# A change to a kernel

A Trainium2 kernel in Tile. Each change is traced through the code before it is run; then its result is given, and at the end why.

## The inputs

From the reference program:

~~~python
D_MODEL = 1024
BATCH = 1
SEQ = 1024
DEPTH = 2
CTX_LEN = 256
GRID_W = 64
N_EVEN = (DEPTH + 1) // 2
N_ODD = DEPTH // 2
A_GROUPS = 4
A_GROUP_DIM = 128
A_WIDTH = A_GROUPS * A_GROUP_DIM
A_CHUNK = 128
B_HEADS = 4
B_HEAD_DIM = 128
B_WIDTH = B_HEADS * B_HEAD_DIM
B_CONV = 3
GDN_CHUNK = 64
AB_SPLITS = (A_WIDTH, 2 * A_WIDTH, 2 * A_WIDTH + 3 * B_WIDTH, 2 * A_WIDTH + 4 * B_WIDTH,
             2 * A_WIDTH + 4 * B_WIDTH + 2 * B_HEADS)
AB_IN = 2 * A_WIDTH + 4 * B_WIDTH + 4 * B_HEADS
AB_MIX = A_WIDTH + B_WIDTH
C_HEADS = 8
C_NOPE = 128
C_ROPE = 64
C_VDIM = 128
C_Q_LORA = 384
C_KV_LORA = 256
C_IN = C_Q_LORA + C_KV_LORA + C_ROPE
Q_BLOCK = 128
ROPE_THETA = 10000.0
D_FF = 2816
FFN_CONV = 3
EPS = 1e-6
kernel_name = 'hybrid_gmlp_gdn_mla_convffn_prefix'
~~~

The reference program's inputs, by name, type and shape:

~~~text
x: float32 [1, 1024, 1024]
c: float32 [1, 1024]
ctx: float32 [1, 256, 1024]
c_ctx: float32 [1024]
ada_w: float32 [2, 1024, 6144]
ada_b: float32 [2, 6144]
norm1_g: float32 [2, 1024]
norm2_g: float32 [2, 1024]
ab_w_in: float32 [1, 1024, 3088]
a_ln_g: float32 [1, 512]
a_ln_b: float32 [1, 512]
a_ws: float32 [1, 4, 128, 128]
a_bs: float32 [1, 4, 128]
b_conv_w: float32 [1, 3, 1536]
b_a_log: float32 [1, 2, 4]
b_dt_bias: float32 [1, 2, 4]
b_norm_g: float32 [1, 128]
ab_w_out: float32 [1, 1024, 1024]
mla_w_in: float32 [1, 1024, 704]
mla_q_norm_g: float32 [1, 384]
mla_kv_norm_g: float32 [1, 256]
mla_w_uq: float32 [1, 384, 1536]
mla_w_ukv: float32 [1, 256, 2048]
mla_w_out: float32 [1, 1024, 1024]
ffn_w_up: float32 [2, 1024, 5632]
ffn_conv_w: float32 [2, 3, 5632]
ffn_w_down: float32 [2, 2816, 1024]
final_g: float32 [1024]
~~~

## The kernel

This version passes the check below. Parts that the changes do not touch are left out, as marked.

~~~python
import math
from contextlib import ExitStack
import concourse.bass as bass
import concourse.tile as tile
from concourse import mybir
F32 = mybir.dt.float32
F32R = mybir.dt.float32r
AF = mybir.ActivationFunctionType
ALU = mybir.AluOpType
AX = mybir.AxisListType
PSUM = bass.MemoryType.PSUM
DRAM = bass.MemoryType.DRAM
P = 128
D = 1024
KD = D // P
SEQ = 1024
CTX = 256
NT = SEQ + CTX
NC = NT // P
# ... lines 20 to 22 left out
NH = 4
CHN = [(0, 256), (256, 512), (768, 512)]
ROUNDS = [[0, 1, 2, 9], [3, 8, 4, 7], [5, 6]]
# ... lines 26 to 28 left out
QLT = 3
KVT = 2
def f(ap):
    return ap.bitcast(F32)
def bc(ap, axis, n):
    a = ap.unsqueeze(axis)
    shape = list(a.shape)
    shape[axis] = n
    return a.broadcast_to(shape)
def drain(*gens):
    for g in gens:
        for _ in g:
            pass
def weave(main, fill, n=1, rest=True):
    for _ in main:
        for _ in range(n):
            next(fill, None)
    if rest:
        drain(fill)
def par(*gens):
    alive = True
    while alive:
        alive = False
        for g, n in gens:
            for _ in range(n):
                if next(g, self_end) is not self_end:
                    alive = True
        yield
# ... lines 57 to 63 stand in the diff
        def get(i):
            if i not in made and i < len(srcs):
                made[i] = self.weights(pool, srcs[i], shape, tag, eng, bufs_raw, bufs)
            return made.get(i)
        return get
    def __init__(self, nc, tc, I, out, dbg=None):
        self.nc, self.tc, self.I, self.out, self.dbg = nc, tc, I, out, dbg or {}
# ... lines 71 to 80 left out
    def dump(self, name, ap):
        if name in self.dbg:
            self.nc.sync.dma_start(self.dbg[name], ap)
    def bank(self, name="b"):
        return self.ps.tile([P, 512], F32, tag="b", name=name)
# ... lines 86 to 93 left out
    def split(self, hi, lo, src, eng):
        self.cast(eng, hi, src)
        self.nc.vector.tensor_tensor(lo, src, f(hi), ALU.subtract)
    def mm3(self, ps, ws, xs, first=True, last=True):
        nc = self.nc
        n = len(ws)
        for i, ((wh, wl), (xh, xl)) in enumerate(zip(ws, xs)):
# ... lines 101 to 103 left out
    def weights(self, pool, src, shape, tag, eng, bufs_raw=2, bufs=2):
        nc = self.nc
        raw = pool.tile(shape, F32, tag=tag + "r", name=tag + "r", bufs=bufs_raw)
# ... lines 107 to 111 left out
    def temps(self, pool, tag="n", nsq=3, nt=2, nr=2):
        def get(name):
            t = {"m": "sq", "t": "sq"}.get(name, name)
            b = {"sq": nsq, "r": nr, "h": nt}.get(t, 1)
            return pool.tile([P, 512], F32, tag=tag + t, name=tag + name, bufs=b)
        return get
    def rnorm(self, tmp, xs, cn, d, res):
        nc = self.nc
        g = min(4, len(xs))
        ps = self.bank("nsum")
        last = {i % g: i for i in range(len(xs))}
        for i, x in enumerate(xs):
            sq = tmp("sq")[:, :cn]
# ... lines 125 to 147 left out
    def affine(self, t, k, gs, sh, hi, lo):
        self.nc.scalar.activation(t, t, AF.Identity, scale=gs[:, k:k + 1], bias=sh[:, k:k + 1])
        self.split(hi, lo, t, "pool")
    def mod_h(self, tmp, xs, cn, gs, sh, h):
        nc = self.nc
        res = []
        yield from self.rnorm(tmp, xs, cn, D, res)
        for k, x in enumerate(xs):
# ... lines 156 to 162 stand in the diff
            ps = self.bank("adat")
            for t in range(4):
                nc.tensor.transpose(ps[:, t * P:(t + 1) * P], m[:, t * P:(t + 1) * P], self.ident)
            md = self.mod[l][:, 4 * u:4 * u + 4, :]
            nc.vector.tensor_reduce(md, ps.rearrange("p (t g r) -> p t r g", t=4, g=4)[:, :, 0:2, :],
                                    axis=AX.X, op=ALU.add)
# ... lines 169 to 175 stand in the diff
                finish(*last)
                last = None
            if t == 0:
                m = self.cp.tile([P, 512], F32, tag="adam", name="adam", bufs=1)
            ps = self.bank("ada")[:, :P]
# ... lines 181 to 200 left out
    def ffn(self, l, hv, xv, segs, cs, first, g2, G, fill=None, tail=None):
# ... lines 202 to 205 left out
        with ExitStack() as es:
            wp = es.enter_context(tc.tile_pool(name="ffw", bufs=2))
# ... lines 208 to 260 left out
                raw = wp.tile([P, D], F32, tag="wur", name="wdr", bufs=3)
# ... lines 262 to 272 left out
            for gi, g in enumerate(groups):
# ... lines 274 to 282 left out
                for ci in g:
                    a = up(ci, first if ci == 0 else cs, pump)
                    if ci == g[-1]:
                        drain(prev)
# ... lines 287 to 291 left out
            if fill is not None:
                drain(fill)
            pend = iter(())
            for c0, cn in cs:
# ... lines 296 to 298 left out
                drain(pend)
# ... lines 300 to 302 left out
            drain(pend)
    def carve(self, sp, n):
        a = sp.tile([P, n], F32, tag="raw", name="ca")
        b = sp.tile([P, n], F32, tag="y0", name="cb")
# ... lines 307 to 309 left out
        def get(name):
            if name in cnt:
                cnt[name] += 1
                return a[:, h[cnt[name] % 2]] if name == "sq" else (b, c)[cnt[name] % 2][:, h[1]]
            return {"pt": c[:, h[0]], "m": a[:, h[0]], "t": a[:, h[1]], "r": b[:, h[0]]}[name]
# ... lines 315 to 317 left out
        for s0, sn, _ in segs:
# ... lines 319 to 323 left out
    def proj(self, w, hh, hl, c0, cn):
        ps = self.bank("proj")[:, :cn]
        self.mm3(ps, [(w[0][:, k, :], w[1][:, k, :]) for k in range(KD)],
                 [(hh[:, k, c0:c0 + cn], hl[:, k, c0:c0 + cn]) for k in range(KD)])
        return ps
    def mixer0(self, l0c, gp):
        nc, tc, I, dr = self.nc, self.tc, self.I, self.dr
        hp = tc.alloc_tile_pool(name="h0", bufs=1)
        hh = hp.tile([P, KD, NT], F32R, name="hh")
        hl = hp.tile([P, KD, NT], F32R, name="hl")
# ... lines 334 to 387 stand in the diff
        xs = []
        for c0, cn in CHN:
            x = xp.tile([P, KD, cn], F32, name=f"x0_{c0}")
            nc.sync.dma_start(x, I["x"][:, :, c0:c0 + cn])
            xs.append(x)
        for x, (c0, cn) in zip(xs, CHN):
            res = []
            drain(self.rnorm(tmps, [x[:, k, :] for k in range(KD)], cn, D, res))
            for k in range(KD):
                (nc.gpsimd if k % 3 == 2 else nc.vector).tensor_tensor(x[:, k, :], x[:, k, :], res[0], ALU.mult)
        drain(ada)
        self.consts()
        self.sh1, self.gs1 = self.modv(0, 0), self.gains(0, 1, self.ng[:, 0])
        for x, (c0, cn) in zip(xs, CHN):
            r = 1 if c0 < CTX else 0
            for k in range(KD):
                self.affine(x[:, k, :], k, self.gs1[:, r, :], self.sh1[:, r, :], hh[:, k, c0:c0 + cn],
# ... lines 405 to 411 stand in the diff
                for k in range(KD):
                    q = k % 4
                    nc.tensor.matmul(ps[32 * q:32 * q + 32, :cn], self.wab[:, k, :], f(h[:, k, c0:c0 + cn]),
# ... lines 415 to 424 stand in the diff
            if n == 0:
                get(i + 1)
            evac(ps, c0, cn)
            yield
    def conv_evac(self, ct, raw, y):
        def evac(ps, c0, cn):
            self.nc.scalar.activation(raw[:, c0:c0 + cn], ps, AF.Copy)
            self.nc.scalar.activation(y[:, c0:c0 + cn], ps, AF.Copy, scale=self.bconv[:, ct, 1:2])
        return evac
    def qk(self, get, i0, sp, hh, hl, kq):
        segs = [(0, CTX, 1), (CTX, SEQ, 0)]
        typ = 1 if i0 == 0 else 0
        y = [kq[:, 1 - typ, hd].rearrange("p c i -> p (c i)") for hd in range(NH)]
        ct = [NH * typ + hd for hd in range(NH)]
        room = lambda: sp.tile([P, NT], F32, tag="raw", name="raw")
        def finish(hd, raw):
            self.conv_taps(y[hd], raw, self.bconv[:, ct[hd], :], segs)
            self.act(y[hd], y[hd], AF.Silu)
        if i0 == 0:
            get(0)
            get(1)
            raws = [room(), room()]
            for c0, cn in CHN:
                for hd in range(2):
                    self.conv_evac(ct[hd], raws[hd], y[hd])(self.proj(get(hd), hh, hl, c0, cn), c0, cn)
                    yield
            get(2)
            for hd in range(2):
                finish(hd, raws[hd])
        for hd in range(2 if i0 == 0 else 0, NH):
            raw = room()
            yield from self.products(get, i0 + hd, hh, hl, self.conv_evac(ct[hd], raw, y[hd]))
            finish(hd, raw)
    def vtiles(self, get, i0, sp, hh, hl):
        segs = [(0, CTX, 1), (CTX, SEQ, 0)]
        tok = iter(())
# ... lines 461 to 477 stand in the diff
                nc.gpsimd.tensor_scalar(g, g, self.bng[:, 0:1], 0.0, op0=ALU.mult, op1=ALU.add)
                nc.sync.dma_start(self.dr["sg"][:, ct, c0:c0 + cn], g)
            yield from self.products(get, i0 + ct, hh, hl, evac)
    def l2norm(self, sp, kq, typ):
        nc, dr = self.nc, self.dr
        def finish(hd, ci, cc, sq):
            n = cc * P
            src = kq[:, 1 - typ, hd, ci:ci + cc, :].rearrange("p c i -> p (c i)")
# ... lines 486 to 490 left out
            nc.vector.tensor_scalar(m, ps, sc, EPS * sc, op0=ALU.mult, op1=ALU.add)
            self.rsqrt(r, m, sq)
            nc.gpsimd.tensor_tensor(src, src, r, ALU.mult)
            if ci == 8:
                nc.sync.dma_start(dr["t4"][:, :, 1 - typ, hd, :].rearrange("c p i -> p c i"), kq[:, 1 - typ, hd])
        pend, tok = None, iter(())
        for hd in range(NH):
# ... lines 498 to 518 stand in the diff
            ps = self.bank("tt")
            for c in range(cc):
                nc.tensor.transpose(ps[:, c * P:(c + 1) * P], src[:, ci + c, :], self.ident)
            t = pool.tile([P, 4, P], F32, tag="tok", name="tok")[:, :cc, :]
            nc.scalar.copy(t.rearrange("p c i -> p (c i)"), ps[:, :cc * P])
            nc.sync.dma_start(dst[ci:ci + cc, :, hd, :].rearrange("c p d -> p c d"), t)
            yield
    def gates(self, sp, gp, ab):
        nc, tc, I = self.nc, self.tc, self.I
# ... lines 528 to 534 left out
        self.act(nz, nz, AF.Ln, bias=1.0)
# ... lines 536 to 555 left out
        ps = self.bank("cum")
# ... lines 557 to 573 left out
        ps = self.bank("gct")
# ... lines 575 to 578 left out
    def gdn_load(self, sp, c):
        nc = self.nc
        rb = sp.tile([P, 8, P], F32, tag="rb", name="rb")
        nc.sync.dma_start(rb, self.gcd[c * 8:(c + 1) * 8, :].partition_broadcast(P))
        kq = sp.tile([P, 2, NH, P], F32, tag="kqc", name="kqc")
        nc.sync.dma_start(kq, self.dr["t4"][c, :, 0:2])
        return rb, kq
    def gdn_chunk(self, sp, c, rb, kq):
        nc, dr = self.nc, self.dr
# ... lines 588 to 613 left out
    def gdn_inv(self, bp, r):
        nc, dr = self.nc, self.dr
        chunks = ROUNDS[r]
        half = 16 * len(chunks)
# ... lines 618 to 626 left out
        nt = bp.tile([P, 32, 32], F32, name="nt", tag="nt")
        x = bp.tile([P, 32, 32], F32, name="xb", tag="xb")
        tmp = bp.tile([P, 256 + 16], F32, name="tmp", tag="tmp")
# ... lines 630 to 647 left out
    def block(t, c, d, b):
        for r, rd in enumerate(ROUNDS):
            if c in rd:
                p0 = d * 16 * len(rd) + rd.index(c) * 16 + b * 4
                return t[r, p0:p0 + 4].rearrange("n m c -> m n c")
    def proj_u(self, get, i0, sp, hh, hl):
        nc = self.nc
        for ct in range(4):
            def evac(ps, c0, cn):
                u = sp.tile([P, 512], F32, tag="u", name="u")[:, :cn]
# ... lines 658 to 670 stand in the diff
            rs = sp.tile([P, 1], F32, tag="rs", name="rs")
            nc.vector.bn_stats(st, v)
            nc.vector.bn_aggr(mv, st)
# ... lines 674 to 688 stand in the diff
        for c in range(NC):
            t0 = c * P
            u = sp.tile([P, 4, P], F32, tag="uu", name="uu")
            nc.sync.dma_start(u, dr["u"][:, :, t0:t0 + P])
# ... lines 693 to 702 stand in the diff
            prev = (c, v, u)
            yield
        mix(*prev)
# ... lines 706 to 712 stand in the diff
            d1 = gp.tile([P, 4, 64], F32, name=f"D1{i}")
            nc.gpsimd.memset(e, 0.0)
            nc.gpsimd.memset(d1, 0.0)
            Es.append(e)
            D1s.append(d1)
        chunk = lambda d, s: s if d == 0 else ((1 - s) if s < 2 else 11 - s)
        hsl = [slice(0, 4), slice(4, 8)]
        T = {}
        def loads(s):
# ... lines 722 to 728 stand in the diff
                    bs = slice(32 * b, 32 * b + 32)
                    nc.sync.dma_start(t["E"][bs, hsl[d], bs], self.block(dr["einv"], c, d, b))
                    if b // 2 == d:
                        nc.sync.dma_start(t["D1"][bs, :, 32 * (b % 2):32 * (b % 2) + 32], self.block(dr["dinv"], c, d, b))
                b = 2 - d
                nc.sync.dma_start(t["d2"][32 * b:32 * b + 32], self.block(dr["dinv"], c, d, b))
                nc.sync.dma_start(t["nm"][:, d], dr["na"][c, :, d, 0])
# ... lines 736 to 741 stand in the diff
            for name, b in (("ke", 1), ("kd", 2), ("qg", 2), ("wt", 1)):
                t[name] = sp.tile([P, 8, P], F32, tag=name, name=name, bufs=b)
            mg = self.merge(sp, t)
            next(mg)
# ... lines 746 to 755 left out
            drain(mg)
            yield
            for d in range(2):
                ps = self.bank("wt")
                for h in range(4):
                    i = 4 * d + h
# ... lines 762 to 769 stand in the diff
            t = T.pop(s)
            cs, E, t4 = t["cs"], t["E"], t["t4"]
            nxt = prep(s + 1) if s + 1 < NC else iter(())
            vn = sp.tile([P, 8, P], F32, tag="vn", name="vn", bufs=1)
            Sn = sp.tile([P, 8, P], F32, tag="S", name="S")
            for d in range(2):
                ps = self.bank("vn")
# ... lines 777 to 783 left out
                if d == 0:
                    drain(outs)
                next(nxt, None)
            for d in range(2):
                ps = self.bank("su")
                for h in range(4):
                    i = 4 * d + h
                    hs = slice(h * P, (h + 1) * P)
# ... lines 792 to 803 stand in the diff
                c = cs[d]
                ps = self.bank("oo")
# ... lines 806 to 811 left out
                if any(chunk(1 - d, q) == c for q in range(s)):
                    nc.vector.tensor_tensor(o[:, :, c, :], pv, o[:, :, c, :], ALU.add)
                    done.append(c)
                else:
                    nc.scalar.activation(o[:, :, c, :], pv, AF.Copy)
                next(nxt, None)
            if s + 2 < NC:
                loads(s + 2)
# ... lines 820 to 827 stand in the diff
        E, D1, d2, nm = t["E"], t["D1"], t["d2"], t["nm"]
        mm = lambda ps, l, r: nc.tensor.matmul(ps, l, r, start=True, stop=True, skip_group_check=True)
# ... lines 830 to 872 left out
    def gdn_out(self, sp, o, chunks):
# ... lines 874 to 876 left out
        for c in chunks:
            sq = sp.tile([P, 512], F32, tag="osq", name="osq")
# ... lines 879 to 883 left out
        for c, sq, sg in sqs:
            r = sp.tile([P, 512], F32, tag="osr", name="osr", bufs=1)
            m = sp.tile([P, 512], F32, tag="osm", name="osm", bufs=1)
            ps = self.bank("on")
            nc.tensor.matmul(ps, self.ones, sq, start=True, stop=True)
            nc.vector.tensor_scalar(m, ps, 1.0 / P, EPS, op0=ALU.mult, op1=ALU.add)
# ... lines 890 to 916 stand in the diff
                nc.vector.scalar_tensor_tensor(out=dst, in0=ps, scalar=g1[:, r, ot:ot + 1], in1=dst,
                                               op0=ALU.mult, op1=ALU.add)
                yield
    def mla_in(self, hh, hl, ckh, ckl, krh, krl, cqh, cql):
        nc, tc, I = self.nc, self.tc, self.I
        with ExitStack() as es:
            rp = es.enter_context(tc.tile_pool(name="r1", bufs=1))
            wp = es.enter_context(tc.tile_pool(name="w1", bufs=2))
            sp = es.enter_context(tc.tile_pool(name="s1", bufs=1))
            tmps = self.temps(sp, nr=1)
# ... lines 927 to 929 left out
            pend = iter(())
            get(0)
            get(1)
            for c0, cn in CHN:
                for t in range(KVT):
                    nc.scalar.copy(ckr[:, t, c0:c0 + cn], self.proj(get(t), hh, hl, c0, cn))
                drain(pend)
                pend = self.sub_norm(tmps, [ckr[:, t, c0:c0 + cn] for t in range(KVT)], cn, 256, self.kvg,
                                     lambda t, c0=c0, cn=cn: (ckh[:, t, c0:c0 + cn], ckl[:, t, c0:c0 + cn]))
                next(pend)
            for t in range(QLT):
                for i, (c0, cn) in enumerate(LAT):
# ... lines 942 to 944 left out
                    drain(pend)
                    if t == QLT - 1:
                        pend = self.sub_norm(tmps, [cqr[:, k, c0:c0 + cn] for k in range(QLT)], cn, 384, self.qg_,
                                             lambda k, c0=c0, cn=cn: (cqh[:, k, c0:c0 + cn], cql[:, k, c0:c0 + cn]))
                        next(pend)
            for c0, cn in CHN:
                ps = self.proj(get(5), hh, hl, c0, cn)
                drain(pend)
# ... lines 953 to 976 left out
        nc, tc, I, dr = self.nc, self.tc, self.I, self.dr
# ... lines 978 to 1007 left out
    def attention(self, ckh, ckl, krh, krl, o, fq, release):
        nc, tc, I, dr = self.nc, self.tc, self.I, self.dr
        NK = NT // P
        NQ = SEQ // P
        wp = tc.alloc_tile_pool(name="wat", bufs=1, side="right")
        kp = tc.alloc_tile_pool(name="kat", bufs=2, side="right")
        hd = {}
# ... lines 1015 to 1030 left out
                vs = [[kp.tile([P, NK, P], F32R, tag=f"v{a}", name=f"v{a}", bufs=3) for a in "hl"] for _ in range(2)]
# ... lines 1032 to 1051 left out
        sp = tc.alloc_tile_pool(name="sat", bufs=2, side="right")
# ... lines 1053 to 1094 left out
        for h in range(AH):
# ... lines 1096 to 1112 left out
            drain(nxt)
# ... lines 1114 to 1118 left out
    def out1(self, o, xa, g1, hA, gs2, sh2):
        nc, tc, I = self.nc, self.tc, self.I
        with ExitStack() as es:
# ... lines 1122 to 1146 left out
            drain(pend)
    def run(self):
        nc, tc, I = self.nc, self.tc, self.I
        with ExitStack() as es:
            self.ps = es.enter_context(tc.tile_pool(name="ps", bufs=8, space=PSUM))
            self.dp = es.enter_context(tc.tile_pool(name="dram", bufs=1, space=DRAM))
            cp = self.cp = es.enter_context(tc.tile_pool(name="const", bufs=1))
            l0c = tc.alloc_tile_pool(name="l0c", bufs=1, side="right")
# ... lines 1155 to 1170 left out
            dr = self.dr = dict(t4=dt("t4", [NC, P, 4, NH, P]), na=dt("na", [NC, P, 2, 2, 4, P]),
                                dinv=dt("dinv", [len(ROUNDS), P, 32, 32]), einv=dt("einv", [len(ROUNDS), P, 32, 32]),
                                sg=dt("sg", [P, 4, NT]), u=dt("u", [P, 4, NT]), ya=dt("ya", [P, 4, NT]),
                                xt=dt("xtd", [P, KD, SEQ]), qn=dt("qn", [AH, P, 2, SEQ]), qr=dt("qrd", [AH, P, SEQ]))
            self.gcd = dt("gcd", [NC * 8, P])
            cst2 = l0c.tile([P, 5, P], F32, name="cst2")
            self.tri = [cst2[:, 0, :], cst2[:, 1, :]]
            self.mask = [cst2[:, 2, :], cst2[:, 3, :]]
            self.sel = cst2[:, 4, :16]
# ... lines 1180 to 1255 stand in the diff
            g1, sh2, gs2, g2 = m1["g1"], m1["sh2"], m1["gs2"], m1["g2"]
            ckp = tc.alloc_tile_pool(name="ck", bufs=1)
            ckh = ckp.tile([P, KVT, NT], F32R, name="ckh")
            ckl = ckp.tile([P, KVT, NT], F32R, name="ckl")
            krh = ckp.tile([P, NT], F32R, name="krh")
            krl = ckp.tile([P, NT], F32R, name="krl")
            cqp = tc.alloc_tile_pool(name="cq", bufs=1)
# ... lines 1263 to 1274 left out
            xap = tc.alloc_tile_pool(name="xa2", bufs=1)
            xa = xap.tile([P, KD, SEQ], F32, name="xa2")
# ... lines 1277 to 1281 left out
            hp = tc.alloc_tile_pool(name="hB", bufs=1, side="right")
            hB = [hp.tile([P, KD, 512], F32R, name=f"hB{i}") for i in range(2)]
            with tc.tile_pool(name="n3", bufs=1) as np_:
                drain(self.mod_h(self.temps(np_), [xa[:, k, 512:] for k in range(KD)], 512, gs2[:, 0, :], sh2[:, 0, :],
                                 lambda k: (hB[0][:, k, :], hB[1][:, k, :])))
            hv = lambda k, c0, cn: tuple(t[:, k, c0 % 512:c0 % 512 + cn] for t in (hB if c0 >= 512 else hA))
            xv = lambda k, c0, cn: xa[:, k, c0:c0 + cn]
# ... lines 1289 to 1299 left out
def _tiles(np, w, kd):
    return w.reshape(kd, P, -1, P).transpose(2, 1, 0, 3)
def _cols(np, v):
    a = v.reshape(v.shape[:-1] + (-1, P))
    return np.moveaxis(a, -1, 0)
def _layout(np, i):
    T = lambda a: a.T.reshape(KD, P, -1).transpose(1, 0, 2)
    o = {}
    o["x"] = np.concatenate([T(i["ctx"][0]), T(i["x"][0])], axis=2)
    o["cc"] = np.stack([i["c"][0], i["c_ctx"]]).reshape(2, KD, P).transpose(2, 1, 0)
    o["ada_w"] = np.stack([_tiles(np, i["ada_w"][l], KD) for l in range(2)])
# ... lines 1311 to 1318 stand in the diff
    o["b_conv"] = _cols(np, i["b_conv_w"][0]).transpose(0, 2, 1)
    o["f_conv"] = _cols(np, i["ffn_conv_w"]).transpose(0, 1, 3, 2)
    o["b_norm_g"] = i["b_norm_g"][0][:, None]
# ... lines 1322 to 1328 stand in the diff
    w = i["mla_w_in"][0]
    kr = w[:, 640:704]
    o["w_in1"] = _tiles(np, np.concatenate([w[:, :640], kr, kr], axis=1), KD)
    o["kv_g"] = _cols(np, i["mla_kv_norm_g"][0])
    o["q_g"] = _cols(np, i["mla_q_norm_g"][0])
    w = i["mla_w_uq"][0].reshape(384, AH, 192)
    o["w_uq"] = _tiles(np, np.concatenate([w[:, :, :128].reshape(384, -1), w[:, :, 128:].reshape(384, -1)], axis=1), QLT)
# ... lines 1336 to 1351 left out
    inv = np.float32(10000.0) ** (-np.arange(16, dtype=np.float32) / np.float32(16))
# ... lines 1353 to 1355 left out
    return {k: np.ascontiguousarray(v, dtype=np.float32) for k, v in o.items()}
def kernel(**inputs):
    import numpy as np
    import concourse.bacc as bacc
    from concourse.bass_utils import run_bass_kernel_spmd
    arrays = _layout(np, {k: np.asarray(v) for k, v in inputs.items()})
# ... lines 1362 to 1368 stand in the diff
~~~

## The check

Each version is built for the chip and then run in the instruction-level simulator with its race detector on. The run must end, and the outputs must be finite and agree with the reference within bounds. A version can fail by a data race, a semaphore race, a deadlock, NaN or inf, wrong values, a read of memory that it has not written, or a refusal by the build. The simulator fills memory that was never written with NaN and refuses most reads of bytes that still belong to an earlier tile. Tile gives a tile its slot at its first write; tiles of one tag take their slots in the order in which the code first writes them, while other ready work may be reordered; a deadlock over slots is found when the kernel is built.

## Change 1, to the kernel above

~~~diff
--- before.py
+++ after.py
@@ -57,7 +57,8 @@
 self_end = object()
 def chain(*gens):
     for g in gens:
-        yield from g
+        for _ in g:
+            yield
 class Kern:
     def stream(self, pool, srcs, shape, tag, eng, bufs_raw=2, bufs=2):
         made = {}
@@ -156,7 +157,7 @@
             t = tmp("h")[:, :cn]
             (nc.gpsimd if k % 3 == 2 else nc.vector).tensor_tensor(t, x, res[0], ALU.mult)
             self.affine(t, k, gs, sh, *h(k))
-    def ada(self, pool, tag, l, tiles):
+    def ada(self, pool, tag, l, tiles, bufs):
         nc = self.nc
         last, m = None, None
         def finish(u, m):
@@ -169,7 +170,11 @@
             nc.vector.tensor_tensor(md, md, bc(self.adab[:, l, 4 * u:4 * u + 4], 2, 2), ALU.add)
         for i in tiles:
             t = i % 4
-            w = pool.tile([P, KD, P], F32, tag=tag, name="adaw", bufs=3)
+            if bufs:
+                w = pool.tile([P, KD, P], F32, tag=tag, name="adaw", bufs=bufs)
+            else:
+                a, b, dt = (("wir", 3, F32), ("wih", 2, F32R), ("wil", 2, F32R))[i % 7 % 3]
+                w = f(pool.tile([P, KD, P], dt, tag=a, name="adaw", bufs=b))
             nc.sync.dma_start(w, self.I["ada_w"][l, i])
             yield
             if last is not None:
@@ -334,54 +339,83 @@
         ab = gp.tile([P, NC, 16], F32, name="ab")
         wp = tc.alloc_tile_pool(name="qkvw", bufs=2)
         with tc.tile_pool(name="x0", bufs=1, side="right") as xp:
-            self.norm0(xp, hh, hl, self.ada(wp, "wir", 0, range(16)))
+            self.norm0(xp, hh, hl, self.ada(wp, "", 0, range(16), 0))
         self.dump("h", hh.bitcast(F32))
-        order = [4, 5, 6, 7, 0, 1, 2, 3] + list(range(8, 20))
+        order = [4, 5, 6, 7, 0, 1, 2, 3, 8, 9, 10, 11, 16, 17, 18, 19, 12, 13, 14, 15]
         get = self.stream(wp, [I["w_t"][ct] for ct in order], [P, KD, P], "wi", "pool", 3)
         kqp = tc.alloc_tile_pool(name="kq", bufs=1, side="right")
         kq = kqp.tile([P, 2, NH, NC, P], F32, name="kq")
-        ada = self.ada(wp, "wir", 0, range(16, 48))
+        ada = self.ada(wp, "wir", 0, range(16, 48), 3)
         with tc.tile_pool(name="qkvs", bufs=2) as sp:
-            weave(self.qk(get, 0, sp, hh, hl, kq), ada, 2, False)
             def side():
-                self.alphabeta(sp, hh, hl, ab)
-                yield
+                for _ in range(5):
+                    yield
+                yield from self.alphabeta(sp, hh, hl, ab)
                 yield from self.gates(sp, gp, ab)
+                for _ in range(3):
+                    yield
                 yield from self.l2norm(sp, kq, 1)
-            weave(self.qk(get, 4, sp, hh, hl, kq), par((ada, 2), (side(), 2)))
-            weave(self.vtiles(get, 8, sp, hh, hl), par((ada, 2), (self.l2norm(sp, kq, 0), 1)))
+                yield from self.l2norm(sp, kq, 0)
+            sd = side()
+            weave(self.qk(get, 0, sp, hh, hl, kq), par((ada, 2), (sd, 1)), 1, False)
+            weave(self.qk(get, 4, sp, hh, hl, kq), par((ada, 2), (sd, 1)), 1, False)
+            weave(self.vtiles(get, 8, sp, hh, hl), par((ada, 2), (sd, 1)))
         self.dump("ab", ab)
         kqp.release()
-        bp = tc.alloc_tile_pool(name="ginv", bufs=1, side="right")
+        bp = tc.alloc_tile_pool(name="ginv", bufs=1)
+        ug = tc.alloc_tile_pool(name="ug", bufs=2)
         invs = [self.gdn_inv(bp, r) for r in range(len(ROUNDS))]
-        rp = tc.alloc_tile_pool(name="wvr", bufs=1, side="right")
-        wvr = rp.tile([P, KD, 512], F32, name="wvr")
         with tc.tile_pool(name="gpre", bufs=2) as sp:
-            nc.sync.dma_start(wvr, I["w_v"])
             def chunks():
-                load = None
-                for r, rd in enumerate(ROUNDS):
-                    for c in rd:
-                        nxt = self.gdn_load(sp, c)
-                        yield
-                        if load is not None:
-                            self.gdn_chunk(sp, *load)
-                            if c == rd[0]:
-                                next(invs[r - 1])
-                            yield
-                        load = (c, *nxt)
-                self.gdn_chunk(sp, *load)
-                next(invs[-1])
-            weave(chain(self.gate(get, 12, sp, hh, hl), self.proj_u(get, 16, sp, hh, hl)), chunks())
-        wp.release()
+                seq = [(r, c) for r, rd in enumerate(ROUNDS) for c in rd]
+                load, done = [self.gdn_load(sp, seq[0][1])], None
+                yield
+                yield
+                for i, (r, c) in enumerate(seq):
+                    if i + 1 < NC:
+                        load.append(self.gdn_load(sp, seq[i + 1][1]))
+                    self.gdn_chunk(sp, c, *load.pop(0))
+                    if done is not None:
+                        next(invs[done])
+                    done = r if c == ROUNDS[r][-1] else None
+                    yield
+                next(invs[done])
+            weave(self.proj_u(get, 12, ug, hh, hl), chunks())
         self.dump("t4", dr["t4"])
         inv = chain(*invs)
-        with tc.tile_pool(name="gmv", bufs=2) as wp:
-            weave(self.spatial(wp, wp, hh, hl, wvr), inv, 1, False)
-        rp.release()
+        with tc.tile_pool(name="gmv", bufs=2) as sp:
+            wv = [sp.tile([P, KD, 512], F32R, name=f"wv{a}", bufs=1) for a in "hl"]
+            weave(self.gate(get, 16, range(2), ug, hh, hl), chain(self.spatial_weights(wp, wv), inv), 1, False)
+            weave(self.spatial(sp, hh, hl, *wv), inv, 1, False)
+        l0c.release()
+        self.wo = tc.alloc_tile_pool(name="wo0", bufs=2, side="right")
+        self.wo_get = self.stream(self.wo, [I["w_out0"][0, ot] for ot in range(KD)], [P, 4, P], "wo", "pool")
+        self.yp = tc.alloc_tile_pool(name="y0", bufs=1, side="right")
+        yh = self.yp.tile([P, 4, NT], F32R, name="yah")
+        yl = self.yp.tile([P, 4, NT], F32R, name="yal")
+        def ya():
+            for c0 in range(0, NT, 256):
+                t = self.yp.tile([P, 4, 256], F32, tag="yr", name="yr", bufs=2)
+                nc.sync.dma_start(t, dr["ya"][:, :, c0:c0 + 256])
+                yield
+                self.split_y(yh[:, :, c0:c0 + 256], yl[:, :, c0:c0 + 256], t)
+            self.wo_get(0)
+        weave(self.gate(get, 16, range(2, 4), ug, hh, hl), par((inv, 2), (ya(), 1)))
+        ug.release()
+        bp.release()
+        wp.release()
         hp.release()
         self.dump("ya", dr["ya"])
-        return inv, bp
+        return yh, yl
+    def split_y(self, yh, yl, src):
+        for k in range(4):
+            self.split(yh[:, k, :], yl[:, k, :], src[:, k, :], "act")
+    def spatial_weights(self, wp, wv):
+        for t in range(4):
+            raw = wp.tile([P, KD, P], F32, tag="wir", name="wvr", bufs=3)
+            self.nc.sync.dma_start(raw, self.I["w_t"][20 + t])
+            self.split(wv[0][:, :, t * P:(t + 1) * P], wv[1][:, :, t * P:(t + 1) * P], raw, "act")
+            yield
     def norm0(self, xp, hh, hl, ada):
         nc, I = self.nc, self.I
         tmps = self.temps(xp)
@@ -405,7 +439,7 @@
                             hl[:, k, c0:c0 + cn])
     def alphabeta(self, sp, hh, hl, ab):
         nc = self.nc
-        abt = sp.tile([P, NT], F32, tag="raw", name="abt")
+        abt = sp.tile([P, NT], F32, tag="abt", name="abt", bufs=1)
         for c0, cn in CHN:
             ps = self.bank("ab")
             for a, h in enumerate((hh, hl)):
@@ -415,10 +449,12 @@
                                      start=a == 0 and k < 4, stop=a == 1 and k >= 4, tile_position=(0, 32 * q),
                                      skip_group_check=True)
             nc.scalar.copy(abt[:, c0:c0 + cn], ps[:, :cn])
+        yield
         ps = self.bank("abt")
         for c in range(NC):
             nc.tensor.matmul(ps[:, c * 16:(c + 1) * 16], abt[:, c * P:(c + 1) * P], self.sel, start=True, stop=True)
         nc.vector.tensor_copy(ab.rearrange("p c r -> p (c r)"), ps[:, :NC * 16])
+        yield
     def products(self, get, i, hh, hl, evac):
         for n, (c0, cn) in enumerate(CHN):
             ps = self.proj(get(i), hh, hl, c0, cn)
@@ -461,17 +497,18 @@
         for hd in range(NH):
             ct = 2 * NH + hd
             raw, y = [sp.tile([P, NT], F32, tag=t, name=t) for t in ("raw", "y")]
-            for _ in self.products(get, i0 + hd, hh, hl, self.conv_evac(ct, raw, y)):
-                next(tok, None)
+            for i, _ in enumerate(self.products(get, i0 + hd, hh, hl, self.conv_evac(ct, raw, y))):
+                if i:
+                    next(tok, None)
                 yield
             drain(tok)
             self.conv_taps(y, raw, self.bconv[:, ct, :], segs)
             self.act(y, y, AF.Silu)
             tok = self.to_tok(sp, y.rearrange("p (c i) -> p c i", c=NC), self.dr["t4"][:, :, 3], hd)
         drain(tok)
-    def gate(self, get, i0, sp, hh, hl):
-        nc = self.nc
-        for ct in range(4):
+    def gate(self, get, i0, cts, sp, hh, hl):
+        nc = self.nc
+        for ct in cts:
             def evac(ps, c0, cn):
                 g = sp.tile([P, 512], F32, tag="u", name="gate")[:, :cn]
                 self.act(g, ps, AF.Silu)
@@ -498,21 +535,22 @@
             for ci, cc in ((0, 4), (4, 4), (8, 2)):
                 sq = sp.tile([P, 512], F32, tag="sq", name="sq")[:, :cc * P]
                 src = kq[:, 1 - typ, hd, ci:ci + cc, :].rearrange("p c i -> p (c i)")
-                nc.gpsimd.tensor_tensor(sq, src, src, ALU.mult)
+                nc.scalar.activation(sq, src, AF.Square)
                 if pend is not None:
                     finish(*pend)
+                    if ci > 0:
+                        next(tok, None)
                     if pend[1] == 8 and typ == 1:
                         drain(tok)
                         tok = self.to_tok(sp, kq[:, 0, pend[0]], dr["t4"][:, :, 2], pend[0])
-                    elif ci > 0:
-                        next(tok, None)
                 pend = (hd, ci, cc, sq)
                 yield
         finish(*pend)
         drain(tok)
         if typ == 1:
             yield
-            drain(self.to_tok(sp, kq[:, 0, NH - 1], dr["t4"][:, :, 2], NH - 1))
+            yield
+            yield from self.to_tok(sp, kq[:, 0, NH - 1], dr["t4"][:, :, 2], NH - 1)
     def to_tok(self, pool, src, dst, hd):
         nc = self.nc
         for ci, cc in ((0, 4), (4, 4), (8, 2)):
@@ -658,13 +696,14 @@
                 nc.scalar.copy(u, ps)
                 nc.sync.dma_start(self.dr["u"][:, ct, c0:c0 + cn], u)
             yield from self.products(get, i0 + ct, hh, hl, evac)
-    def spatial(self, wp, sp, hh, hl, raw):
+    def spatial(self, sp, hh, hl, wv, wl):
         nc, I, dr = self.nc, self.I, self.dr
-        wv = wp.tile([P, KD, 512], F32R, tag="wvh", name="wvh", bufs=1)
-        wl = wp.tile([P, KD, 512], F32R, tag="wvl", name="wvl", bufs=1)
-        for k in range(KD):
-            self.split(wv[:, k, :], wl[:, k, :], raw[:, k, :], "act")
-        yield
+        ps = self.bank("lnb")
+        for g in range(4):
+            nc.tensor.matmul(ps[:, g * P:(g + 1) * P], self.lnb[:, g * P:(g + 1) * P], self.wst[:, g, :],
+                             start=True, stop=True)
+        bias = self.bsb
+        nc.vector.tensor_tensor(bias, ps.rearrange("p (g i) -> p g i", g=4), bias, ALU.add)
         def tail(c, v):
             st = sp.tile([P, 6], F32, tag="st", name="st")
             mv = sp.tile([P, 2], F32, tag="mv", name="mv")
@@ -674,15 +713,15 @@
             nc.vector.tensor_scalar(rs, mv[:, 1:2], EPS, None, op0=ALU.add)
             nc.gpsimd.tensor_tensor(rs, rs, self.mhalf, ALU.pow)
             nc.vector.tensor_scalar(v, v, mv[:, 0:1], rs, op0=ALU.subtract, op1=ALU.mult)
-            nc.gpsimd.tensor_tensor(v, v, self.lng, ALU.mult)
-            nc.gpsimd.tensor_tensor(v, v, self.lnb, ALU.add)
         def mix(c, v, u):
             ps = self.bank("mix")
             for g in range(4):
                 nc.tensor.matmul(ps[:, g * P:(g + 1) * P], v[:, g * P:(g + 1) * P], self.wst[:, g, :],
                                  start=True, stop=True)
             s = sp.tile([P, 4, P], F32, tag="ss", name="ss")
-            nc.vector.tensor_tensor(s, ps.rearrange("p (g i) -> p g i", g=4), self.bsb, ALU.add)
+            for g in range(4):
+                nc.vector.scalar_tensor_tensor(out=s[:, g, :], in0=ps[:, g * P:(g + 1) * P], scalar=self.lng[:, g:g + 1],
+                                               in1=bias[:, g, :], op0=ALU.mult, op1=ALU.add)
             nc.gpsimd.tensor_tensor(u, s, u, ALU.mult)
             nc.sync.dma_start(dr["ya"][:, :, c * P:(c + 1) * P], u)
         prev = None
@@ -693,10 +732,10 @@
             ps = self.bank("av")
             self.mm3(ps, [(hh[:, k, t0:t0 + P], hl[:, k, t0:t0 + P]) for k in range(KD)],
                      [(wv[:, k, :], wl[:, k, :]) for k in range(KD)])
-            yield
             v = sp.tile([P, 512], F32, tag="av", name="av")
             self.act(u, u, AF.Gelu)
             self.act(v, ps, AF.Gelu)
+            yield
             tail(c, v)
             if prev is not None:
                 mix(*prev)
@@ -706,7 +745,7 @@
     def gdn_scan(self, o):
         nc, tc, dr = self.nc, self.tc, self.dr
         gp = tc.alloc_tile_pool(name="scan1", bufs=1)
-        sp = tc.alloc_tile_pool(name="scan", bufs=2)
+        lp = tc.alloc_tile_pool(name="scan2", bufs=2)
         Es, D1s = [], []
         for i in range(2):
             e = gp.tile([P, 8, P], F32, name=f"E{i}")
@@ -722,7 +761,7 @@
             t = T[s] = dict(E=Es[s % 2], D1=D1s[s % 2], cs=[chunk(0, s), chunk(1, s)])
             for name, shape in (("nm", [P, 2, 4, P]), ("at", [P, 2, 4, P]), ("t4", [P, 2, 3, 4, P]), ("rb", [P, 8, P]),
                                 ("d2", [P, 4, 32])):
-                t[name] = sp.tile(shape, F32, tag=name, name=name)
+                t[name] = lp.tile(shape, F32, tag=name, name=name)
             for d in range(2):
                 c = t["cs"][d]
                 for b in range(4):
@@ -736,6 +775,10 @@
                 nc.sync.dma_start(t["t4"][:, d], dr["t4"][c, :, 1:4])
                 nc.sync.dma_start(t["rb"][:, hsl[d], :], self.gcd[c * 8 + 4 * d:c * 8 + 4 * d + 4, :].partition_broadcast(P))
                 nc.sync.dma_start(t["at"][:, d], dr["na"][c, :, d, 1])
+        loads(0)
+        loads(1)
+        yield
+        sp = tc.alloc_tile_pool(name="scan", bufs=2)
         def prep(s):
             t = T[s]
             cs, t4 = t["cs"], t["t4"]
@@ -762,8 +805,6 @@
                     nc.tensor.matmul(ps[:, h * P:(h + 1) * P], t["ke"][:, i, :], t["E"][:, i, :], start=True, stop=True)
                 nc.scalar.activation(t["wt"][:, hsl[d], :].rearrange("p h i -> p (h i)"), ps, AF.Copy, scale=-1.0)
             yield
-        loads(0)
-        loads(1)
         drain(prep(0))
         S, outs = None, iter(())
         for s in range(NC):
@@ -792,12 +833,14 @@
                     nc.tensor.matmul(ps[:, hs], t["kd"][:, i, :], vn[:, i, :], start=True, stop=True)
                 if s == 0:
                     nc.vector.tensor_copy(Sn[:, hsl[d], :].rearrange("p h i -> p (h i)"), ps)
-                else:
+                elif s + 1 < NC:
                     for h in range(4):
                         i = 4 * d + h
                         nc.vector.scalar_tensor_tensor(out=Sn[:, i, :], in0=S[:, i, :],
                                                        scalar=self.ge[:, cs[d], i:i + 1], in1=ps[:, h * P:(h + 1) * P],
                                                        op0=ALU.mult, op1=ALU.add)
+                if s + 2 == NC:
+                    yield
             next(nxt, None)
             done = []
             for d in range(2):
@@ -820,8 +863,10 @@
             outs = self.gdn_out(sp, o, done)
             next(outs, None)
             S = Sn
+        yield
         drain(outs)
         sp.release()
+        lp.release()
         gp.release()
     def merge(self, sp, t):
         nc = self.nc
@@ -890,27 +935,16 @@
             self.rsqrt(r, m, sq)
             nc.vector.tensor_tensor(o[:, :, c, :], o[:, :, c, :], v(r), ALU.mult)
             nc.gpsimd.tensor_tensor(o[:, :, c, :], o[:, :, c, :], sg, ALU.mult)
-    def out0(self, wp, yp, xa, y, half, g1, chunks):
-        nc, I = self.nc, self.I
-        n = sum(cn for _, cn in chunks)
-        yh = yp.tile([P, 4, n], F32R, tag="yh", name="yh")
-        yl = yp.tile([P, 4, n], F32R, tag="yl", name="yl")
-        get = self.stream(wp, [I["w_out0"][half, ot] for ot in range(KD)], [P, 4, P], "wo", "pool", 3)
-        get(0)
-        off, pos = 0, []
-        for c0, cn in chunks:
-            src = y(c0, cn)
-            for k in range(4):
-                self.split(yh[:, k, off:off + cn], yl[:, k, off:off + cn], src[:, k, :], "act")
-            pos.append((c0, cn, off))
-            off += cn
+    def out0(self, get, ys, xa, g1):
+        nc = self.nc
         for ot in range(KD):
             w = get(ot)
-            for n, (c0, cn, off) in enumerate(pos):
+            for n, (c0, yh, yl) in enumerate(ys):
+                cn = yh.shape[2]
                 r = 1 if c0 < CTX else 0
                 ps = self.bank("wo")[:, :cn]
                 self.mm3(ps, [(w[0][:, k, :], w[1][:, k, :]) for k in range(4)],
-                         [(yh[:, k, off:off + cn], yl[:, k, off:off + cn]) for k in range(4)])
+                         [(yh[:, k, :], yl[:, k, :]) for k in range(4)])
                 if n == 0:
                     get(ot + 1)
                 dst = xa[:, ot, c0:c0 + cn]
@@ -1180,76 +1214,88 @@
             self.wab = l0c.tile([P, KD, 32], F32, name="wab")
             self.bconv = l0c.tile([P, 12, 3], F32, name="bconv")
             self.fconv = cp.tile([P, 2, 2 * FT, 3], F32, name="fconv")
-            self.bng = l0c.tile([P, 1], F32, name="bng")
+            self.bng = cp.tile([P, 1], F32, name="bng")
             self.kvg = cp.tile([P, KVT], F32, name="kvg")
             self.qg_ = cp.tile([P, QLT], F32, name="qgain")
             self.gpar = l0c.tile([P, 2, 8], F32, name="gpar")
             self.wst = l0c.tile([P, 4, P], F32, name="wst")
             self.bsb = l0c.tile([P, 4, P], F32, name="bsb")
-            self.lng = l0c.tile([P, 512], F32, name="lng")
+            self.lng = l0c.tile([P, 4], F32, name="lng")
             self.lnb = l0c.tile([P, 512], F32, name="lnb")
             def consts():
                 for t, src in ((self.bconv, I["b_conv"]), (self.bng, I["b_norm_g"]), (cst2, I["cst"][:, 2:7]),
                                (self.wab, I["w_ab"]), (self.gpar, I["gpar"].partition_broadcast(P)),
                                (self.fconv, I["f_conv"]), (self.kvg, I["kv_g"]), (self.qg_, I["q_g"]),
                                (self.wst, I["a_ws"]), (self.bsb, I["a_bs"].partition_broadcast(P)),
-                               (self.lng, I["a_ln"][0].partition_broadcast(P)),
-                               (self.lnb, I["a_ln"][1].partition_broadcast(P))):
+                               (self.lng, I["a_ln_g"]), (self.lnb, I["a_ln_b"].partition_broadcast(P))):
                     nc.sync.dma_start(t, src)
             self.consts = consts
             cseg, lseg = (0, CTX, 1), (CTX, SEQ, 0)
-            inv, bp = self.mixer0(l0c, cp)
+            yah, yal = self.mixer0(l0c, cp)
             g1, sh2, gs2, g2 = self.modv(0, 2), self.modv(0, 3), self.gains(0, 4, ng[:, 1]), self.modv(0, 5)
             xap = tc.alloc_tile_pool(name="xa", bufs=1)
             xa = xap.tile([P, KD, NT], F32, name="xa")
+            for c0, cn in CHN:
+                nc.sync.dma_start(xa[:, :, c0:c0 + cn], I["x"][:, :, c0:c0 + cn])
+            op = tc.alloc_tile_pool(name="yb", bufs=1)
+            o = op.tile([P, NH, NC, P], F32, name="o")
+            yb = o.rearrange("p h c i -> p h (c i)")
+            scan = self.gdn_scan(o)
+            next(scan)
+            drain(self.out0(self.wo_get, [(c0, yah[:, :, c0:c0 + cn], yal[:, :, c0:c0 + cn]) for c0, cn in CHN], xa, g1))
+            self.yp.release()
+            self.wo.release()
+            def half1(pool):
+                def get(c0, cn):
+                    yh = pool.tile([P, 4, cn], F32R, name=f"ybh{c0}", tag=f"ybh{cn}", bufs=512 // cn)
+                    yl = pool.tile([P, 4, cn], F32R, name=f"ybl{c0}", tag=f"ybl{cn}", bufs=512 // cn)
+                    self.split_y(yh, yl, yb[:, :, c0:c0 + cn])
+                    return c0, yh, yl
+                return get
+            wout = lambda pool: self.stream(pool, [I["w_out0"][1, ot] for ot in range(KD)] * 2, [P, 4, P], "wo", "pool")
+            next(scan)
             with ExitStack() as es2:
-                yp = es2.enter_context(tc.tile_pool(name="y0", bufs=1))
-                wp = es2.enter_context(tc.tile_pool(name="wo0", bufs=2))
-                def ya(c0, cn):
-                    t = yp.tile([P, 4, 512], F32, tag="yr", name="yr", bufs=2)[:, :, :cn]
-                    nc.sync.dma_start(t, dr["ya"][:, :, c0:c0 + cn])
-                    nc.sync.dma_start(xa[:, :, c0:c0 + cn], I["x"][:, :, c0:c0 + cn])
-                    return t
-                weave(self.out0(wp, yp, xa, ya, 0, g1, CHN), inv, 1)
-            bp.release()
-            l0c.release()
-            CHB = [[(0, 256), (512, 512)], [(256, 256), (1024, 256)]]
-            with tc.tile_pool(name="yb", bufs=1) as op:
-                o = op.tile([P, NH, NC, P], F32, name="o")
-                self.gdn_scan(o)
-                yb = o.rearrange("p h c i -> p h (c i)")
-                self.dump("yb", yb)
-                hp = tc.alloc_tile_pool(name="h", bufs=1, side="right")
-                hh = hp.tile([P, KD, NT], F32R, name="hh1")
-                hl = hp.tile([P, KD, NT], F32R, name="hl1")
-                hv = lambda k, c0, cn: (hh[:, k, c0:c0 + cn], hl[:, k, c0:c0 + cn])
-                xv = lambda k, c0, cn: xa[:, k, c0:c0 + cn]
-                def norm(tmp, c0, cn, gs, sh):
-                    r = 1 if c0 < CTX else 0
-                    return self.mod_h(tmp, [xv(k, c0, cn) for k in range(KD)], cn, gs[:, r, :], sh[:, r, :],
-                                      lambda k: hv(k, c0, cn))
-                with ExitStack() as es2:
-                    yp = es2.enter_context(tc.tile_pool(name="y0b", bufs=1))
-                    wp = es2.enter_context(tc.tile_pool(name="wo0b", bufs=2))
-                    np_ = es2.enter_context(tc.tile_pool(name="n0b", bufs=1))
-                    tmps = self.temps(np_, nsq=3, nr=1, nt=2)
-                    pend = iter(())
-                    for cl in CHB:
-                        weave(self.out0(wp, yp, xa, lambda c0, cn: yb[:, :, c0:c0 + cn], 1, g1, cl), pend)
-                        pend = chain(*(norm(tmps, c0, cn, gs2, sh2) for c0, cn in cl))
-                    drain(pend)
+                yp = es2.enter_context(tc.tile_pool(name="y0a", bufs=1, side="right"))
+                wp = es2.enter_context(tc.tile_pool(name="wo0a", bufs=2, side="right"))
+                get = wout(wp)
+                get(0)
+                y = half1(yp)(0, CTX)
+                next(scan)
+                drain(self.out0(get, [y], xa, g1))
+                drain(scan)
+            self.dump("yb", yb)
+            CHB = [(0, 256), (512, 512), (256, 256), (1024, 256)]
+            hp = tc.alloc_tile_pool(name="h", bufs=1, side="right")
+            hh = hp.tile([P, KD, NT], F32R, name="hh1")
+            hl = hp.tile([P, KD, NT], F32R, name="hl1")
+            hv = lambda k, c0, cn: (hh[:, k, c0:c0 + cn], hl[:, k, c0:c0 + cn])
+            xv = lambda k, c0, cn: xa[:, k, c0:c0 + cn]
+            def norm(tmp, c0, cn, gs, sh):
+                r = 1 if c0 < CTX else 0
+                return self.mod_h(tmp, [xv(k, c0, cn) for k in range(KD)], cn, gs[:, r, :], sh[:, r, :],
+                                  lambda k: hv(k, c0, cn))
+            with ExitStack() as es2:
+                yp = es2.enter_context(tc.tile_pool(name="y0b", bufs=1))
+                wp = es2.enter_context(tc.tile_pool(name="wo0b", bufs=2))
+                np_ = es2.enter_context(tc.tile_pool(name="n0b", bufs=1))
+                tmps = self.temps(np_, nsq=3, nr=1, nt=2)
+                get, y = wout(wp), half1(yp)
+                weave(self.out0(get, [y(512, 512)], xa, g1), norm(tmps, 0, CTX, gs2, sh2))
+                weave(self.out0(lambda i: get(KD + i), [y(256, 256), y(1024, 256)], xa, g1), norm(tmps, 512, 512, gs2, sh2))
+                drain(norm(tmps, 256, 256, gs2, sh2), norm(tmps, 1024, 256, gs2, sh2))
+            op.release()
             self.dump("x0", xa[:, :, CTX:])
             self.dump("c0", xa[:, :, :CTX])
             m1 = {}
             def ada1():
-                yield from self.ada(self.ffw, "wur", 1, range(48))
+                yield from self.ada(self.ffw, "wur", 1, range(48), 3)
                 m1.update(sh1=self.modv(1, 0), gs1=self.gains(1, 1, ng[:, 2]), g1=self.modv(1, 2), sh2=self.modv(1, 3),
                           gs2=self.gains(1, 4, ng[:, 3]), g2=self.modv(1, 5))
             def tail0(tmp, c0, cn):
                 yield from norm(tmp, c0, cn, m1["gs1"], m1["sh1"])
                 if c0 >= CTX:
                     nc.sync.dma_start(dr["xt"][:, :, c0 - CTX:c0 - CTX + cn], xa[:, :, c0:c0 + cn])
-            self.ffn(0, hv, xv, [cseg, lseg], CHN, CHB[0] + CHB[1], g2, 1, ada1(), tail0)
+            self.ffn(0, hv, xv, [cseg, lseg], CHN, CHB, g2, 1, ada1(), tail0)
             self.dump("x1", xa[:, :, CTX:])
             self.dump("c1", xa[:, :, :CTX])
             xap.release()
@@ -1311,8 +1357,7 @@
     o["ada_b"] = _cols(np, i["ada_b"])
     o["norm_g"] = _cols(np, np.stack([i["norm1_g"][0], i["norm2_g"][0], i["norm1_g"][1], i["norm2_g"][1], i["final_g"]]))
     w = i["ab_w_in"][0]
-    o["w_t"] = _tiles(np, np.concatenate([w[:, 1024:3072], w[:, :512]], axis=1), KD)
-    o["w_v"] = w[:, 512:1024].reshape(KD, P, 512).transpose(1, 0, 2)
+    o["w_t"] = _tiles(np, np.concatenate([w[:, 1024:3072], w[:, :1024]], axis=1), KD)
     wab = np.zeros((D, 32), np.float32)
     wab[:, :16] = w[:, 3072:]
     o["w_ab"] = wab.reshape(KD, P, 32).transpose(1, 0, 2)
@@ -1322,7 +1367,8 @@
     o["gpar"] = np.stack([i["b_a_log"][0].reshape(8), i["b_dt_bias"][0].reshape(8)])
     o["a_ws"] = i["a_ws"][0].transpose(2, 0, 1)
     o["a_bs"] = i["a_bs"][0]
-    o["a_ln"] = np.stack([i["a_ln_g"][0], i["a_ln_b"][0]])
+    o["a_ln_g"] = _cols(np, i["a_ln_g"][0])
+    o["a_ln_b"] = i["a_ln_b"][0]
     o["w_out0"] = np.stack([_tiles(np, i["ab_w_out"][0][h * 512:(h + 1) * 512], 4) for h in range(2)])
     o["w_up"] = np.stack([_tiles(np, i["ffn_w_up"][l], KD) for l in range(2)])
     o["w_down"] = i["ffn_w_down"].reshape(2, FT, P, D)
@@ -1362,7 +1408,7 @@
     nc = bacc.Bacc("TRN2", target_bir_lowering=False, num_devices=1)
     aps = {k: nc.dram_tensor("in_" + k, v.shape, F32, kind="ExternalInput").ap() for k, v in arrays.items()}
     out = nc.dram_tensor("out", (P, KD, SEQ), F32, kind="ExternalOutput").ap()
-    with tile.TileContext(nc) as tc:
+    with tile.TileContext(nc, schedule_with_timeline_sim=True) as tc:
         Kern(nc, tc, aps, out).run()
     r = run_bass_kernel_spmd(nc, [{"in_" + k: v for k, v in arrays.items()}], core_ids=[0])
     return np.ascontiguousarray(r.results[0]["out"].transpose(2, 1, 0).reshape(1, SEQ, D))
~~~

### Trace

1. Hunks in order.
- `chain`: yields None instead of delegating.
- `ada`: new `bufs`; with 0, tiles rotate over tags wir (3, F32), wih, wil (2, F32R), viewed through `f`.
- `mixer0`: `order` permuted; `alphabeta`, `gates` and `l2norm` go into one `side()`; pools `ginv` and `ug` move left; `wv` is filled from `w_t[20+t]`; `gate` is split in two; `l0c.release()` comes earlier; new pools wo0 and y0 on the right.
- `alphabeta`: own tag "abt", two yields. `vtiles`, `l2norm`: `tok` pacing, `Square` on ScalarE.
- `spatial`, `tail`, `mix`: LayerNorm gain and bias folded in after the matmul; `bsb` updated in place.
- `gdn_scan`: becomes a generator; pool `scan2`; last state update skipped.
- `out0`: takes ready `ys`. `run`: `bng` to `cp`, `lng` [P,4], scan interleaved with `out0`.
- `_layout`: `w_t` has 24 tiles, `a_ln` split. `TileContext` gets `schedule_with_timeline_sim=True`.

2. `ada` with `bufs=0`. For i=0..6, `i % 7 % 3` gives 0,1,2,0,1,2,0, which is 3 wir, 2 wih and 2 wil per seven, matching the slots. Each tile is 8·128·4 = 4096 B whichever the dtype. Does the DMA cast? The destination is `f(...)`, an F32 view, and the source is F32, so `nc.sync` does a plain copy. The Trainium skill, "DMA: Bandwidth & Descriptors", ties a cast to a float32r destination, and the bitcast removes that. The reading lines 181 to 200 are left out.

3. Weight indices. `w_t` = `w[:,1024:3072]` (tiles 0-15), then `w[:,:1024]` (16-19 u, 20-23 v). `order` positions 12-15 hold 16-19, read by `proj_u(get, 12)`. Positions 16-19 hold 12-15, read by `gate(get,16,range(2))` and `range(2,4)`. `spatial_weights` puts tile 20+t into columns t·128 of `wv`, which rebuilds `w[:,512:1024]`. Do the extra wir users starve the stream? After gate ct=1, `get(18)` holds one wih and one wil slot through `spatial`, which uses no wi tag. Each raw tile is freed by its split.

4. `side()` timing, one `sd` step per main yield.
- `qk(0)` yields 6+3+3 = 12 times. Steps 1-5 idle, steps 6-7 run `alphabeta`, and steps 8 onward run `gates`.
- Can `l2norm(…,1)` read head 3 of `kq[:,0]` before it is written? `finish(3)` is traced when the main generator is resumed after step 12. Take the worst case, `gates` with no yield: idle steps are 8-10 and `l2norm` starts at 11. Head h is squared at step 11+3h. Heads 0 and 1 finish after step 6, head 2 after step 9 (squared at 17), and head 3 after step 12 (squared at 20). Each read follows its write.
- `l2norm(…,1)` takes 12+2+3 = 17 steps, 11-27, so `l2norm(…,0)` starts at 28. `qk(4)` covers steps 13-24 and is complete by then.
- `vtiles` drains `par` at the end, so `sd` and `ada` both finish.

5. `tok` pacing in `l2norm`. At (1,0), pend=(0,8) is finished and `tok` is made for head 0. It is stepped at (1,4) and (1,8). At (2,0), ci=0 skips the step and `drain(tok)` emits the third piece. All three pieces are written. In `vtiles`, the pieces come at i=1, i=2 and the `drain`, before tag "y" reuses the slot two heads later.

6. `chunks()`. `seq` has 10 entries. Loads run one ahead in 2 slots. `next(invs[0])` comes after chunk 3 (i=4), `invs[1]` at i=8, and `invs[2]` after the loop with done=2. Each round's chunks are traced first. The remainder of `inv` is drained by the last `weave` before `bp.release()`.

7. Folded LayerNorm. The old result was Σ_t (vn·g+b)[t,d]·W[t,i] + bs. The matmul output partition is d, so this equals g[d]·ps + b[d]·Σ_t W + bs. `lnb` is broadcast over t, so `matmul(ps, lnb, wst)` yields the middle term. `_cols` gives `lng[d,g]`. The algebra matches. The `scalar_tensor_tensor` has one PSUM input and its SBUF operands start at partition 0. The `bias` update is traced once, before any `mix`.

8. Early `l0c.release()`. Who reads l0c tiles afterwards? `gate` reads `bng`, now in `cp`. `gates` gets `gp=cp`. `wst`, `bsb`, `lng` and `lnb` are last read in `spatial`. The scan ran after the release already. The `gdn_inv` body is left out; it still runs after the release, and no printed line of it names an l0c tile.

9. `ya()`. c0 = 0..1024 in five steps of 256. Each piece is loaded, then split after the yield, and `wo_get(0)` follows. `spatial` wrote all of `dr["ya"]` in the earlier `weave`.

10. Scan yields. The first `next` runs `loads(0)` and `loads(1)` after `inv` is drained. The yield under `s + 2 == NC` sits inside the d loop, so s=8 yields twice. The second `next` stops at s=8, d=0.
- `half1(0, CTX)` then reads `o` chunks 0 and 1. Both get their first visit at s=0 and their second at s=1. Their `outs` is drained at s=2 by `if d == 0: drain(outs)`. The data is final.
- The third `next` stops at d=1. `out0` runs, and `drain(scan)` passes the last yield.
- At s=9, `Sn` is never written and the "su" bank is never read. Nothing printed reads `S` after the loop. Whether the "oo" lines 806 to 811 read `Sn` is left out.

11. Pool order.
- Left after `mixer0`: const, xa, yb, scan1, scan2, scan; released scan, scan2, scan1, then y0b group, yb.
- Right: wo0, y0 released in reverse; y0a and wo0a close before `h`.
- Both sides release in last-in-first-out order, as do ug, ginv, qkvw, h0.

12. Space.
- First `out0`: xa 40, o 20, scan1 10, scan2 2·(4+4+12+4+0.5) = 49, y0 20+20+8 = 48, wo0 12 KiB. The total is 179 KiB plus const.
- Scan tail: 119 + scan (ke 4, kd 8, qg 8, wt 4, vn 4, S 8, osq 4, osr 2, osm 2 = 44) + y0a 8 + wo0a 12 = 183 KiB, plus const and the left-out merge and sg tiles.
- Last gate: h0 80, qkvw 28, ginv about 9 printed, ug 4, wo0 12, y0 48 = 181 KiB plus const.
- The Trainium skill, "SBUF — State Buffer", gives about 208 KiB usable. The margin is about 25 KiB for unseen tiles, so the totals cannot be closed.

13. Second half of `out0`. Tag ybh256 has bufs 2 for two live tiles, and ybh512 has bufs 1. The columns covered are 0-255, 512-1023, 256-511 and 1024-1279, which is all 1280. The doubled source list makes `get(8)` equal tile 0 for the second pass, and `get(16)` returns None unused. Each `norm` follows the `out0` of its columns.

14. Weighing. No printed line gives a certain fault. The open risks, in order of meeting, are SBUF space at build and the unwritten `Sn` at s=9. The riskiest new access is the read of `yb[:, :, 0:256]` mid-scan, closed by `if d == 0: drain(outs)` at s=2. The forecast is a pass.

Verdict before the run: it passes the check (chance of passing: 62 in 100).

### Result

The version passed the check.

## Why change 1 passed

A near version produced NaN or inf:

~~~text
NonfiniteError: einv_84 has 4096 nan elements, 100%
~~~

From that version to this one:

~~~diff
--- before.py
+++ after.py
@@ -58,5 +58,6 @@
 def chain(*gens):
     for g in gens:
-        yield from g
+        for _ in g:
+            yield
 class Kern:
     def stream(self, pool, srcs, shape, tag, eng, bufs_raw=2, bufs=2):
~~~

The weak spot is `weave(self.gate(get, 16, range(2), ...), chain(self.spatial_weights(wp, wv), inv), 1, False)`. The gate yields 2·3 = 6 times. Four steps go to `spatial_weights` and two enter `inv`. With `rest` False, the wrapping `chain` is dropped while it is suspended inside `inv`.

The deciding rule is Python's, applied to the code. A dropped generator is closed, and `yield from` passes the close on to its delegate. In the near version this ended `inv` and the round generator it was suspended in. That is `invs[0]` if the left-out body of `gdn_inv` yields at least three times, which leaves `invs[1]` and `invs[2]` after their single `next`. The weaves over `spatial` and the last `gate` then traced no more inversion.

The message fits: 4096 elements is one `block` view, `t[r, p0:p0 + 4]` of 4·32·32. It is likely the first `self.block(dr["einv"], c, d, b)` read in `loads(0)`. The writes of `einv` are left out.

`for _ in g: yield` closes only the wrapper. `inv` stays referenced, and `par((inv, 2), (ya(), 1))` is drained before `bp.release()`. The earlier kernel was safe with `yield from` because `inv` was passed unwrapped and stayed named until its draining `weave`. The pass is a simulator result; the chip was not run.

The trace in hindsight. No step reached the real risk. Step 1 listed the `chain` hunk and never tested it. It also says that `ug` moves left; `ug` is a new pool, and only `ginv` moves. Step 6, "The remainder of `inv` is drained by the last `weave`", is true only because of that hunk. Step 14 named the mid-scan `yb` read as the riskiest access instead.

Step 12 is false in "y0a 8": `bufs=512 // cn` is 2, so two tags of 2·4 KiB give 16 KiB. The scan-tail total is 191 KiB, not 183, and the margin to 208 is about 17 KiB, not 25.

Steps 2, 8, 10 and 12 rested on left-out lines. The result settles the space doubt and, in the simulator, the unwritten `Sn` at s=9.

To carry over. When a change wraps a tracing generator that is resumed later inside another generator and abandons the wrapper part-way (`rest` False), count the steps to see where the wrapper is suspended. Then check that it does not delegate with `yield from`, which closes the shared generator and drops its remaining instructions.
